# A change to a kernel

A Trainium2 kernel in raw Bass. Each change is traced through the code before it is run; then its result is given, and at the end why.

## The inputs

From the reference program:

~~~python
D_MODEL = 1024
BATCH = 1
SEQ = 256
DEPTH = 2
HEAD_DIM = 64
MOBA_HEADS = (D_MODEL // 2) // HEAD_DIM
MOBA_WIDTH = MOBA_HEADS * HEAD_DIM
DIFF_HEADS = (D_MODEL // 2) // (2 * HEAD_DIM)
DIFF_V_DIM = 2 * HEAD_DIM
DIFF_WIDTH = DIFF_HEADS * DIFF_V_DIM
MIX_WIDTH = MOBA_WIDTH + DIFF_WIDTH
IN_WIDTH = 3 * MOBA_WIDTH + 3 * DIFF_WIDTH
MOBA_BLOCK = 256
MOBA_TOPK = 3
MOBA_Q_CHUNK = 64
DENSE_Q_BLOCK = 128
ROPE_THETA = 500000.0
ROPE_DIM = HEAD_DIM // 4
D_FF = -(-(8 * D_MODEL) // (3 * 256)) * 256
N_MOD = 6
EPS = 1e-6
N_MEM = 256
D_MIX = D_MODEL
SB_HEADS = 8
SB_HEAD_DIM = (D_MIX // 2) // SB_HEADS
SB_WIDTH = SB_HEADS * SB_HEAD_DIM
SB_BLOCK = 128
RET_HEADS = 4
RET_HEAD_DIM = (D_MIX // 2) // RET_HEADS
RET_WIDTH = RET_HEADS * RET_HEAD_DIM
RET_CHUNK = 128
ROPE_BASE = 10000.0
IN_COLS = 3 * SB_WIDTH + 4 * RET_WIDTH
XA_HEADS = 4
XA_HEAD_DIM = D_MODEL // XA_HEADS
PEER_HEADS = 8
PEER_NKEYS = 128
PEER_N_EXPERTS = PEER_NKEYS * PEER_NKEYS
PEER_DQ = 256
def setup_inputs(seed=0):
    out = dict(first_inputs(seed))
    for name, value in second_inputs(seed + 1).items():
        if name != "x":
            out[name + "_2"] = value
    return out
def setup_inputs(seed=0):
    import zlib
    import numpy as np
    out = dict(_drawn_inputs(seed))
    spreads = {}
    factors = {'norm_mix': 3.203,
     'moba_q_norm': 5.181,
     'moba_k_norm': 5.237,
     'moba_out_norm': 3.075,
     'diff_q_norm': 4.977,
     'diff_k_norm': 4.772,
     'diff_subln': 3.96,
     'norm_ffn': 3.014,
     'mix_norm_2': 3.706,
     'sb_norm_2': 4.706,
     'ret_norm_2': 6.039,
     'xa_norm_2': 8.0,
     'mem_norm_2': 8.0,
     'peer_norm_2': 10.475,
     'final_norm_2': 31.993}
    for name, (base, spread) in spreads.items():
        noise = np.random.default_rng([zlib.crc32(name.encode()), seed]).standard_normal(out[name].shape)
        drawn = base * np.exp(spread * noise) if base else spread * noise
        out[name] = __import__('jax').numpy.asarray(drawn.astype(out[name].dtype))
    for name, factor in factors.items():
        out[name] = (out[name] * factor).astype(out[name].dtype)
    return out
~~~

## The kernel

This version passes the check below. Parts that the changes do not touch are left out, as marked.

~~~python
import math
from contextlib import ExitStack
import numpy as np
import concourse.bass as bass
from concourse import mybir
P = 128
F32 = mybir.dt.float32
F32R = mybir.dt.float32r
U32 = mybir.dt.uint32
BF16 = mybir.dt.bfloat16
F16 = mybir.dt.float16
I32 = mybir.dt.int32
# ... lines 13 to 15 left out
S = 256
# ... lines 17 to 20 left out
UN = 2048
# ... lines 22 to 33 left out
    def mark(self, key):
        self.n += self.by
        if not self.known:
            self.value[key] = self.n
        return self.sem, self.by
    def at(self, key):
        return self.sem, self.value[key] if self.known else 1
    def has(self, key):
        return key in self.value
# ... lines 43 to 48 left out
class Halves:
    def __init__(self, x):
        v = x.rearrange("p (c h n) -> p c h n", h=2, n=256)
        self.both, self.hi, self.lo = x, v[:, :, 0], v[:, :, 1]
# ... lines 53 to 55 left out
    def wait_ge(self, sem, value):
        if self.past.get(sem, 0) < value:
            self.past[sem] = value
            self.e.wait_ge(sem, value)
class Banks:
    def __init__(self):
        self.where, self.held, self.turn = {}, {}, 0
    def rewind(self):
        self.held, self.turn = {}, 0
    def take(self, key, b):
        if b is None:
            b = 4 + self.turn % 4
            self.turn += 1
        before = self.held.get(b)
        self.held[b] = key
        self.where[key] = b
        return b, before
    def pair(self, key):
        self.turn += self.turn % 2
        b = 4 + self.turn % 4
        self.turn += 2
        before = [self.held.get(b), self.held.get(b + 1)]
        self.held[b] = self.held[b + 1] = key
        self.where[key] = b
        return b, before
# ... lines 81 to 110 left out
    ffn = []
# ... lines 112 to 128 left out
def program(nc, a, out):
# ... lines 130 to 137 left out
    def at(name, off, n, dt):
        return nc.alloc_sbuf_tensor_at(name, [P, n], dt, offset=base + off)
# ... lines 140 to 142 left out
    HT = Halves(at("ht", 57344, 2 * UN, F32R)[:, :])
    OH = [[at(f"oh0{i}", 73728 + 4 * (29696 + 1024 * i), 2048, F16) for i in range(3)],
          [at("oh1a", 65536, 2048, F16), at("oh1b", 65536 + 4096, 2048, F16)]]
# ... lines 146 to 151 stand in the diff
    IOTAH = at("iotah", 204800 + 4 * 1888, 128, F16)
    PS = ctx.enter_context(nc.psum_tensor("banks", [P, 4096], F32))
    bank = [PS[:, i * 512:(i + 1) * 512] for i in range(8)]
    banks = Banks()
    def psum(key):
        return bank[banks.where.get(key, 0)]
# ... lines 158 to 161 left out
    def pair(x):
        return x.rearrange("p (c n) -> p c n", n=256)
    def ag(o, n):
        return AG[:, o:o + n]
# ... lines 166 to 169 left out
    IDN = SM[:, 0:128]
# ... lines 171 to 177 left out
    GQ = SM[:, 1232:1240]
    NLAM = SM[:, 1952:1954]
    ONES = SM[:, 1240:1368]
    NHALF = SM[:, 1368:1400]
# ... lines 182 to 187 stand in the diff
    LEAD = [ag(o, UN) for o in (13312, 15360, 17408, 2048, 4096, 11264, 22528, 24576)]
    XA = ag(0, 2048)
# ... lines 190 to 198 left out
    ROPE = ag(10496, 512)
    PRQ, PRV, QKT, PR, PTR, OO = 13312, 17408, 19456, 23552, 25088, 26624
    LAMB = ag(21504, 512)
    XN2 = ag(2048, 2048)
    CST, DT, TN = 6144, 7168, 8704
    SBQ, SBK, RQ, RK, RT = 8960, 9984, 11008, 12032, 13056
    SBV, RV, SRG, RING, OO2, KT, VM = 15104, 16128, 17152, 18176, 21248, 23296, 25344
    QTX, PB, PTB = 8960, 13056, 14592
    QT, KY, SC = 13312, 17408, 19456
    TV, TIU, TIF, BV, BP, AF, BF = (23552 + 512 * i for i in range(7))
    E1, E2, RP, II, SS = 27136, 29184, 31232, 31744, 32512
    def gcols(l, i):
        return COLS[:, l * 64 + 24 + i * 8:l * 64 + 32 + i * 8]
# ... lines 212 to 230 left out
    first, n = {}, 0
    for name, count in stages:
        first[name] = n
# ... lines 234 to 241 left out
    before = {x: ends[y] for x, y in zip(chain[1:] + ["end"], chain)}
# ... lines 243 to 250 left out
    d_kv, d_k2, d_keys = signal("kv_in", 16), signal("in_const2", 16), signal("in_keys", 16)
# ... lines 252 to 254 left out
    unit, hi_read, turned, scored, valued, modsum, gated = (signal(x) for x in (
        "pe_unit", "pe_hi_read", "pe_turned", "pe_scored", "pe_valued", "pe_modsum", "pe_gated"))
    hi, took_a, squared, part_hi, a_set, a_soft = (signal(x) for x in (
        "act_hi", "act_took", "act_squared", "act_part_hi", "act_setup", "act_soft"))
    lo, took_v, part_lo, mac, v_set, normal, v_soft, roped_v, top, hot = (signal(x) for x in (
        "dve_lo", "dve_took", "dve_part_lo", "dve_mod", "dve_setup", "dve_norm", "dve_soft", "dve_rope", "dve_top",
        "dve_hot"))
    inv, p_add, p_keep, p_mul = (signal(x) for x in ("pool_inverse", "pool_add", "pool_keep", "pool_mul"))
    kv_scratch = [nc.dram_tensor(f"kvs{l}", [P, 4096], F32, kind="Internal").ap() for l in range(DEPTH)]
    scratch = nc.dram_tensor("xs", [2 * P, D], F32, kind="Internal").ap()
# ... lines 265 to 267 left out
    def fence(on, stage):
# ... lines 269 to 276 stand in the diff
    prior = dict(zip(chain[1:], chain))
    def added(on, stage, i):
        if stage[0] in ("mix1", "ffn"):
            on.wait_ge(*(p_add if i < 2 else normal).at((*stage, "x", i)))
        else:
            on.wait_ge(*took_v.at(("y", *stage, i)))
# ... lines 283 to 288 left out
    def region(on, l, u):
# ... lines 290 to 296 stand in the diff
            on.wait_ge(*took_v.at(("top", l, 1)))
# ... lines 298 to 300 left out
    def tensor(e, on):
        used = [0]
        def evicted(held):
            if took_a.has(held):
                on.wait_ge(*took_a.at(held))
            if took_v.has(held):
                on.wait_ge(*took_v.at(held))
        def clear(key, b=None):
            b, held = banks.take(key, b)
            evicted(held)
            return b
        def warm(name, n, b=7):
            clear(("warm", *name), b)
            on.wait_ge(*d_const.at(0))
            for _ in range(n):
                e.matmul(bank[b][:, 0:256], IDN, SM[:, 0:256], start=True, stop=True)
        def modulation(l, part, b=None, between=None):
# ... lines 318 to 332 left out
        def gate_row(l, g, bs=(None, None), part=(0, 1)):
            on.wait_ge(*mac.at((l, 1 + g, 7)))
            for q in part:
                b = clear(("mg", l, g, q), bs[q])
                e.matmul(bank[b][:, :], ONES, MACC[l, 1 + g][:, g * 1024 + q * 512:g * 1024 + (q + 1) * 512], start=True,
                         stop=True).then_inc(*modsum.mark((l, "gate", g, q)))
        def take():
            k = used[0]
# ... lines 341 to 359 stand in the diff
            for n in range(2):
                for q in range(8):
                    m = e.matmul(bank[b + n][:, 0:256], w[:, q, c[n]], M.hi[:, q], start=False, stop=q == 7,
# ... lines 363 to 383 stand in the diff
            for n in range(2):
# ... lines 385 to 389 left out
        def b_unit(keys, M, half, ready, b=(None, None), between=None):
            k = take()
            if half == 0:
                for t in range(2):
# ... lines 394 to 400 stand in the diff
                        e.matmul(psum(keys[t])[:, :], M.hi[:, half * 4 + q, o], h[:, q, :], start=half == 0 and q == 0,
                                 stop=False, skip_group_check=True)
# ... lines 403 to 408 left out
            for t in range(2):
                for q in range(4):
                    o = slice(t * 128, (t + 1) * 128)
# ... lines 412 to 418 stand in the diff
            def high(i):
                if opens:
# ... lines 421 to 430 left out
            def low(i):
# ... lines 432 to 435 left out
                if i == 3:
                    m.then_inc(*unit.mark(k))
                elif closes:
                    m.then_inc(*unit.mark(("y", *stage, i)))
# ... lines 440 to 445 stand in the diff
            for i in range(4):
                high(i)
            on.wait_ge(*lo.at(k))
            for i in range(4):
                low(i)
        def turn(name, q, src, dg, b=None):
            b = clear((*name, q), b)
            for k in range(2):
                for t in range(2):
                    o = bank[b][:, k * 256 + t * 128:k * 256 + t * 128 + 128]
                    x = src[:, t * 1024 + (2 * q + k) * 128:t * 1024 + (2 * q + k + 1) * 128]
                    if dg is None:
                        m = e.transpose(o, x, IDN)
# ... lines 459 to 464 stand in the diff
                turn(name, q, src, dg)
        def first_mixer(l):
# ... lines 467 to 505 left out
                def rows(n, h, first, count):
                    return AG[64 * (h % 2):64 * (h % 2) + 64, QKT + n * 1024 + h // 2 * 256 + first:][:, 0:count]
# ... lines 508 to 554 left out
            def fill(f):
# ... lines 556 to 562 stand in the diff
                else:
# ... lines 564 to 572 left out
            project(("o1", l), ("mix1", l), OO)
# ... lines 574 to 582 stand in the diff
                    for q in (2, 3):
                        out_part(name, o, q, 4 + q if stage == ("mix1", 0) else None)
        def feed_forward(l):
            name = ("ffn", l)
            modulation(l, 1, None, lambda q: gate_row(l, 1, (0, 1), (q,)))
            turn_all(name, XA, DG[0])
# ... lines 589 to 608 stand in the diff
                    k = AG[p0:p0 + 64, SBK + c * 256 + (i > 1) * 128:][:, 0:128]
# ... lines 610 to 647 left out
            def retention_values(h):
# ... lines 649 to 657 left out
                e.matmul(bank[3][:, o], w[:, 128:256], v[0], start=True, stop=False)
# ... lines 659 to 665 stand in the diff
                    a_unit(("r", l, i - 6), HT, ready)
# ... lines 667 to 685 left out
                if i == 13:
                    retention_values(2)
# ... lines 688 to 702 stand in the diff
# ... lines 703 to 718 left out
            def values(h):
# ... lines 720 to 723 left out
                for i in range(2):
                    for j in range(2):
                        m = e.matmul(bank[b][:, i * 256:(i + 1) * 256], ag(VM + j * 1024 + h * 256 + i * 128, 128),
# ... lines 727 to 733 stand in the diff
# ... lines 734 to 748 left out
            project(2)
# ... lines 750 to 761 stand in the diff
                    on.wait_ge(*took_v.at(("pq", l, h)))
                    on.wait_ge(*d_keys.at(l))
                    for t in range(2):
                        for p in range(2):
                            m = e.matmul(bank[b][:, (t * 2 + p) * 128:(t * 2 + p + 1) * 128],
# ... lines 767 to 772 stand in the diff
                B = w[:, 1024:2048].rearrange("p (c t j) -> p c t j", t=8, c=2)
                b = clear(("hot", l, half, g), 4 * half + g % 4)
                on.wait_ge(*hot.at((l, half, g)))
# ... lines 776 to 793 left out
                def between():
                    for g in due:
                        gate(0, g)
# ... lines 797 to 799 left out
            for v in range(64):
# ... lines 801 to 803 left out
                if v == 31:
# ... lines 805 to 811 stand in the diff
# ... lines 812 to 815 left out
    def scalar(e, on):
        at, used = [0], [0]
        def upto(k):
            while at[0] <= min(k, total - 1):
# ... lines 820 to 826 left out
                e.activation(whi(j), slot[u][0], ACT.Copy).then_inc(*hi.mark(j))
        def take():
            k = used[0]
# ... lines 830 to 838 stand in the diff
                e.activation(junk[:, (i % 2) * 512:(i % 2 + 1) * 512], src[:, i * 512:(i + 1) * 512], ACT.Square,
                             scale=1.0 / 32, accum_out=ss[:, i:i + 1]).then_inc(*squared.mark((*name, i)))
        def turn_scaled(key, scale, M, free):
            on.wait_ge(*turned.at(key))
            free()
# ... lines 844 to 850 stand in the diff
            on.wait_ge(*unit.at(k))
            e.copy(pair(dst), parts(key)[0]).then_inc(*took_a.mark(key))
# ... lines 853 to 869 left out
        def copy(dst, key, ready):
            ready()
            e.copy(dst, psum(key)[:, :]).then_inc(*took_a.mark(key))
# ... lines 873 to 876 left out
        def softmax(key, spans, scales, dst, st):
            on.wait_ge(*v_soft.at((*key, "nb")))
            for i, (c0, c1) in enumerate(spans):
                nb, sm = ST[:, st + 3 * i + 1:st + 3 * i + 2], ST[:, st + 3 * i + 2:st + 3 * i + 3]
                e.activation(dst[:, c0:c1], psum(key)[:, c0:c1], ACT.Exp, bias=nb, scale=scales[i],
                             accum_out=sm).then_inc(*took_a.mark(key))
# ... lines 883 to 890 left out
        last_h = [0]
        def first_mixer(l):
            name = ("mix1", l)
            def since():
                if l:
                    fence(on, name)
# ... lines 897 to 915 left out
            for nb in range(6):
# ... lines 917 to 923 left out
                for t in range(2):
# ... lines 925 to 931 stand in the diff
                            *squared.mark(key))
# ... lines 933 to 1004 left out
            def since():
                fence(on, name)
# ... lines 1007 to 1033 left out
        def second_mixer(l):
# ... lines 1035 to 1041 stand in the diff
                key = ("sb", l, h)
# ... lines 1043 to 1052 left out
            def sticks(h):
                key = ("sb", l, h)
                on.wait_ge(*scored.at(("stick", l, h)))
                e.activation(ag(RING + (h % 3) * 768, 384), psum(key)[:, 0:384], ACT.Exp).then_inc(*took_a.mark(key))
            os = [ag(OO2 + t * 1024, 1024) for t in range(2)]
# ... lines 1058 to 1079 stand in the diff
                    logits(i - 2)
# ... lines 1081 to 1097 left out
        def cross(l):
# ... lines 1099 to 1115 stand in the diff
                if h >= 2:
                    on.wait_ge(*valued.at(("xo", l, h - 2)))
# ... lines 1118 to 1144 left out
        def peer(l):
# ... lines 1146 to 1160 stand in the diff
                else:
                    region(on, l, 0)
                    apart(ag(0, 512), ("a", l, 0), k)
                if i:
# ... lines 1165 to 1171 stand in the diff
                    on.wait_ge(*unit.at(mm1 if v < 2 else mm1 + v - 1))
# ... lines 1173 to 1214 left out
    def vector(e, on):
        at, used = [0], [0]
# ... lines 1217 to 1259 left out
        def take():
            k = used[0]
            used[0] += 1
            upto(k + 1)
            return k
        def inverse(name, slot_):
            c = 16 * slot_
            on.wait_ge(*squared.at((*name, 3)))
            e.scalar_tensor_tensor(ST[:, c + 4:c + 6], ST[:, c:c + 4:2], EPS, ST[:, c + 1:c + 4:2], ALU.add,
                                   ALU.add).then_inc(*normal.mark((*name, "sum")))
        def diag(name, slot_, free, between=lambda: None):
            inverse(name, slot_)
            between()
            on.wait_ge(*inv.at(name))
            on.wait_ge(*d_const.at(0))
            free()
            for i in range(2):
                e.tensor_scalar(DG[slot_][:, i * 128:(i + 1) * 128], IDN, ST[:, 16 * slot_ + 6 + i:16 * slot_ + 7 + i],
# ... lines 1278 to 1288 stand in the diff
                *part_lo.mark(key))
# ... lines 1290 to 1307 left out
        def add(stage, gate):
            late = []
            for i in range(4):
# ... lines 1311 to 1316 left out
                l, c, g = gate
# ... lines 1318 to 1326 stand in the diff
            for t in range(2):
# ... lines 1328 to 1332 left out
        def head_scale(name, os, n, d, col):
            rs = ST[:, col + 2 * n:col + 4 * n]
            on.wait_ge(*inv.at(name))
            for t in range(2):
                o = os[t].rearrange("p (n d) -> p n d", n=n)
# ... lines 1338 to 1344 stand in the diff
                e.tensor_reduce(ST[:, st + 3 * i:st + 3 * i + 1], psum(key)[:, c0:c1], X, ALU.max).then_inc(
# ... lines 1346 to 1355 stand in the diff
                rest((*name, q), g, HT)
        def first_mixer(l):
            name = ("mix1", l)
            v8 = lambda x: x.rearrange("p (n d) -> p n d", n=8)
            def since():
                if l:
                    fence(on, name)
# ... lines 1363 to 1367 left out
            def rope(n):
# ... lines 1369 to 1381 left out
                    e.tensor_scalar(QS[:, x:x + 16], rs, 0.125, None, ALU.mult).then_inc(*roped_v.mark((l, n, "scale")))
                    e.tensor_scalar(QN[:, x:x + 16], rs, -0.125, None, ALU.mult).then_inc(*roped_v.mark((l, n, "scale")))
                else:
                    for t in range(2):
                        e.tensor_tensor(q[:, t], q[:, t], rs[:, t * 8:(t + 1) * 8].unsqueeze(2).broadcast_to([P, 8, 64]),
# ... lines 1387 to 1393 stand in the diff
# ... lines 1394 to 1423 left out
                def ready():
                    if i >= 4:
                        on.wait_ge(*turned.at(("pt", l, i - 4)))
                    since()
# ... lines 1428 to 1504 left out
            def since():
                fence(on, name)
# ... lines 1507 to 1530 left out
        def second_mixer(l):
# ... lines 1532 to 1540 stand in the diff
                key = ("ret", l, h)
                on.wait_ge(*scored.at(key))
                on.wait_ge(*p_mul.at(("r", l, 3)))
# ... lines 1544 to 1551 stand in the diff
                    w = ag(RING + (h % 3) * 768, 768)
# ... lines 1553 to 1571 left out
                e.tensor_reduce(mu[:, t * 4:t * 4 + 4], raw[t], X, ALU.add).then_inc(*normal.mark(("o2", l, "sum")))
            out_parts(("o2", l), l, (0, 1))
            on.wait_ge(*normal.at(("o2", l, "sum")))
            e.tensor_scalar(mu, mu, 1.0 / 128, None, ALU.mult).then_inc(*normal.mark(("o2", l, "mu")))
# ... lines 1576 to 1597 left out
        def cross(l):
# ... lines 1599 to 1605 stand in the diff
                def ready():
                    if h >= 3:
# ... lines 1608 to 1614 stand in the diff
                e.reciprocal(ri, sm).then_inc(*v_soft.mark(("xr", l, h)))
                on.wait_ge(*v_soft.at(("xr", l, h)))
# ... lines 1617 to 1619 left out
            def values(h):
# ... lines 1621 to 1623 left out
                e.tensor_tensor(MT.lo[:, c], pair(psum(key)[:, :]), MT.hi[:, c].bitcast(F32), ALU.subtract).then_inc(
                    *took_v.mark(key))
# ... lines 1626 to 1632 stand in the diff
# ... lines 1633 to 1783 left out
        def gate_step(l, half, due, new):
            for g in new:
                one_hot(l, half, g)
            for g in due:
# ... lines 1788 to 1798 stand in the diff
# ... lines 1799 to 1803 left out
# ... lines 1804 to 1809 stand in the diff
# ... lines 1810 to 1932 left out
        used[0] = 4
# ... lines 1934 to 1946 left out
    def gpsimd(e, on):
        def inverse(name, slot_):
            c = 16 * slot_
            on.wait_ge(*v_set.at("ones"))
            on.wait_ge(*normal.at((*name, "sum")))
            e.tensor_tensor(ST[:, c + 6:c + 8], ST[:, c + 4:c + 6], NHALF[:, 0:2], ALU.pow).then_inc(*inv.mark(name))
# ... lines 1953 to 1975 left out
        def second_mixer(l):
            inverse(("mix2", l), 0)
            sinc, cosc = ag(CST + 512, 512), ag(CST, 512)
            def rotary(i):
# ... lines 1980 to 1989 left out
                e.tensor_tensor(dst, dst, m2, ALU.add).then_inc(*p_mul.mark(("r", l, i)))
            def keep(x, key):
# ... lines 1992 to 1997 stand in the diff
# ... lines 1998 to 2028 left out
        at, used = [0], [0]
# ... lines 2030 to 2048 left out
        def take():
            k = used[0]
            used[0] += 1
            upto(k + 1)
            return k
# ... lines 2054 to 2158 left out
    for engine in (tensor, scalar, vector, gpsimd, sync):
# ... lines 2160 to 2174 left out
    inv = np.float32(500000.0) ** (-np.arange(0, 16, 2, dtype=np.float32) / np.float32(16))
# ... lines 2176 to 2250 left out
~~~

## The check

Each version is built for the chip and then run in the instruction-level simulator with its race detector on. The run must end, and the outputs must be finite and agree with the reference within bounds. A version can fail by a data race, a semaphore race, a deadlock, NaN or inf, wrong values, a read of memory that it has not written, or a refusal by the build. The simulator fills memory that was never written with NaN and refuses most reads of bytes that still belong to an earlier tile.

## Change 1, to the kernel above

~~~diff
--- before.py
+++ after.py
@@ -146,6 +146,7 @@
     AG = at("big", 73728, 32768, F32)
     HID = Halves(at("hid", 73728 + 4 * 30720, 2048, F32R)[:, :])
     MT = Halves(at("mt", 73728 + 4 * 28672, 4096, F32R)[:, :])
+    RAWT = Halves(at("rawt", 73728 + 4 * 4096, 4096, F32R)[:, :])
     SM = at("small", 204800, 2000, F32)
     IDNB = at("idnb", 204800 + 4 * 1888, 128, BF16)
     MASKB = at("maskb", 204800 + 4 * 1816, 128, BF16)
@@ -182,6 +183,8 @@
     ST = SM[:, 1400:1880]
     QS, QN = ST[:, 224:256], ST[:, 256:288]
     DG = [SM[:, 256:512], SM[:, 512:768]]
+    ROWS = DG[1].unsqueeze(1).broadcast_to([P, 2, 256])
+    RMS, SCALES = ST[:, 6:8], ST[:, 8:12]
     GATE = [ag(2048 + 1024 * g, 1024) for g in range(2)]
     MACC = {(l, c): ag(4096 if (l, c) in ((0, 2), (1, 1)) else 6144, 2048) for l in range(DEPTH) for c in range(3)}
     SIDE = [ag(13312, UN), ag(15360, UN)]
@@ -269,8 +272,11 @@
         on.wait_ge(*lo.at(min(before[stage] + 1, total - 1)))
         if stage == ("mix2", 0):
             on.wait_ge(*d_kvout[1].at(1))
-    def normed(on, name, q):
-        on.wait_ge(*(part_lo if name[0] in ("mix1", "ffn") else took_v).at((*name, q)))
+    def normed(on, name, c):
+        if name[0] in ("mix1", "ffn"):
+            on.wait_ge(*part_lo.at((*name, c // 2)))
+        else:
+            on.wait_ge(*took_v.at((*name, c // 2) if c % 2 else (*name, c // 2, "even")))
     def shifts(l, part):
         o = l * 32 + part * 16
         return MODC[:, o:o + 8], MODC[:, o + 8:o + 16]
@@ -290,7 +296,7 @@
         if u < 12:
             for t in range(2):
                 on.wait_ge(*d_spill[t].at(l))
-            normed(on, ("peer", l), 3)
+            normed(on, ("pn", l), 7)
         if u >= 26:
             on.wait_ge(*scored.at(("ps", l, 7)))
         if u >= 38:
@@ -341,19 +347,19 @@
             used[0] += 1
             on.wait_ge(*hi.at(k))
             return k
-        def wide_unit(key, M, ready, between=None):
+        def wide_unit(key, M, ready, between=None, head=False):
             k = take()
             b, held = banks.pair(key)
             h, w = whi(k).rearrange("p (k n) -> p k n", k=8), wlo(k).rearrange("p (k n) -> p k n", k=8)
             c = [slice(n * 128, (n + 1) * 128) for n in range(2)]
-            for n in range(2):
-                evicted(held[n])
-                for q in range(8):
-                    if n == 0 and q % 2 == 0:
-                        ready(q // 2)
-                    m = e.matmul(bank[b + n], h[:, q, c[n]], M.both[:, q * 512:(q + 1) * 512], start=q == 0, stop=False,
-                                 skip_group_check=True)
-                if n == 0 and between is not None:
+            for n, q in ((n, q) for q in range(8) for n in range(2)) if head else ((n, q) for n in range(2) for q in range(8)):
+                if q == 0:
+                    evicted(held[n])
+                if n == 0:
+                    ready(q)
+                m = e.matmul(bank[b + n], h[:, q, c[n]], M.both[:, q * 512:(q + 1) * 512], start=q == 0, stop=False,
+                             skip_group_check=True)
+                if (n, q) == (0, 7) and between is not None:
                     between()
             m.then_inc(*hi_read.mark(k))
             on.wait_ge(*lo.at(k))
@@ -363,21 +369,20 @@
                                  skip_group_check=True)
             m.then_inc(*unit.mark(k))
             return k
-        def a_unit(key, M, ready, between=None, b=None):
+        def a_unit(key, M, ready, between=None, b=None, head=False):
             k = take()
             b = clear(key, b)
             h, w = whi(k).rearrange("p (k n) -> p k n", k=8), wlo(k).rearrange("p (k n) -> p k n", k=8)
             o = [bank[b][:, n * 256:(n + 1) * 256] for n in range(2)]
             c = [slice(n * 128, (n + 1) * 128) for n in range(2)]
-            for n in range(2):
-                for q in range(8):
-                    if n == 0 and q % 2 == 0:
-                        ready(q // 2)
-                    e.matmul(o[n], h[:, q, c[n]], M.hi[:, q], start=n == 0 and q == 0, stop=False,
+            for n, q in ((n, q) for q in range(8) for n in range(2)) if head else ((n, q) for n in range(2) for q in range(8)):
+                if n == 0:
+                    ready(q)
+                e.matmul(o[n], h[:, q, c[n]], M.hi[:, q], start=n == 0 and q == 0, stop=False,
+                         skip_group_check=True)
+                m = e.matmul(o[n], h[:, q, c[n]], M.lo[:, q], start=False, stop=False,
                              skip_group_check=True)
-                    m = e.matmul(o[n], h[:, q, c[n]], M.lo[:, q], start=False, stop=False,
-                                 skip_group_check=True)
-                if n == 0 and between is not None:
+                if (n, q) == (0, 7) and between is not None:
                     between()
             m.then_inc(*hi_read.mark(k))
             on.wait_ge(*lo.at(k))
@@ -394,7 +399,7 @@
                     clear(keys[t], b[t])
             h, w = whi(k).rearrange("p (k n) -> p k n", k=4), wlo(k).rearrange("p (k n) -> p k n", k=4)
             for pair in range(2):
-                ready(2 * half + pair)
+                ready(4 * half + 2 * pair + 1)
                 for t in range(2):
                     for q in (2 * pair, 2 * pair + 1):
                         o = slice(t * 128, (t + 1) * 128)
@@ -412,7 +417,7 @@
                     m = e.matmul(psum(keys[t])[:, :], M.hi[:, half * 4 + q, o], w[:, q, :], start=False,
                                  stop=half == 1 and q == 3, skip_group_check=True)
             m.then_inc(*unit.mark(k))
-        def c_unit(stage, M, o, opens, closes, ready):
+        def c_unit(stage, M, o, opens, closes, ready, between=None):
             k = take()
             h, w = whi(k).rearrange("p (k n) -> p k n", k=2), wlo(k).rearrange("p (k n) -> p k n", k=2)
             ready()
@@ -440,6 +445,8 @@
             if closes:
                 on.wait_ge(*lo.at(k))
                 for i in range(4):
+                    if i == 3 and between is not None:
+                        between()
                     high(i)
                     low(i)
                 return
@@ -459,6 +466,17 @@
                     else:
                         m = e.matmul(o, x, dg[:, t * 128:(t + 1) * 128], start=True, stop=True)
             m.then_inc(*turned.mark((*name, q)))
+        def turn_rows(name, t):
+            for q in range(4):
+                if t == 0:
+                    clear((*name, q))
+                added(on, prior[name], 2 * t + q // 2)
+                for k in range(2):
+                    c = 2 * q + k
+                    m = e.transpose(psum((*name, q))[:, k * 256 + t * 128:k * 256 + t * 128 + 128],
+                                    XA[:, t * 1024 + c * 128:t * 1024 + (c + 1) * 128], IDN)
+                if t:
+                    m.then_inc(*turned.mark((*name, q)))
         def turn_all(name, src, dg):
             on.wait_ge(*normal.at((*name, "diag")))
             for q in range(4):
@@ -556,7 +574,7 @@
                 if f < 4:
                     def ready(q):
                         normed(on, ("m", l), q)
-                        if q % 2:
+                        if q % 4 == 3:
                             step(f * n)
                     b_unit([("V", l, f // 2, t) for t in range(2)], MT, f % 2, ready, b=(2, 3),
                            between=None if l else lambda: step(f * n + 1))
@@ -574,9 +592,9 @@
         def out_part(name, o, q, b=None):
             on.wait_ge(*normal.at((*name, "scaled", q // 2)))
             turn(name, q, ag(o, 2048), None, b)
-        def project(name, stage, o):
+        def project(name, stage, o, between=None):
             for i in range(4):
-                c_unit(stage, HT, i * 2, i == 0, i == 3, lambda: normed(on, name, i))
+                c_unit(stage, HT, i * 2, i == 0, i == 3, lambda: normed(on, name, 2 * i + 1), between)
                 if i == 1:
                     if stage == ("mix1", 0):
                         gate_row(0, 0, (4, 5))
@@ -589,20 +607,25 @@
             def down(i):
                 c_unit(name, HID, (i % 2) * 2, i == 0, i == 10, lambda: on.wait_ge(*part_lo.at(("hid", l, i))))
             for i in range(11):
-                wide_unit(("g", l, i), HT, lambda q: normed(on, name, q))
+                wide_unit(("g", l, i), HT, lambda q: normed(on, name, q), head=i == 0)
                 wide_unit(("u", l, i), HT, lambda q: normed(on, name, q))
                 if i:
                     down(i - 1)
             down(10)
         def second_mixer(l):
             name = ("mix2", l)
-            warm(name, 6 if l else 9)
-            turn_all(name, XA, DG[0])
+            if l == 0:
+                turn_rows(name, 0)
+            turn_rows(name, 1)
             def ready(q):
                 normed(on, name, q)
+            def rows():
+                b = clear(("rows", l), 0)
+                on.wait_ge(*normal.at((*name, "diag")))
+                e.matmul(bank[b][:, 0:256], ONES, DG[0], start=True, stop=True).then_inc(*turned.mark(("rows", l)))
             def logits(h):
                 b = clear(("sb", l, h), 2 + h % 2)
-                on.wait_ge(*took_a.at(("f", l, 2 * (h // 4) + 1)))
+                on.wait_ge(*took_v.at(("f", l, 2 * (h // 4) + 1)))
                 p0, c = 64 * (h % 2), h // 2
                 for i in range(3):
                     q = AG[p0:p0 + 64, SBQ + c * 256 + (i > 0) * 128:][:, 0:128]
@@ -659,7 +682,9 @@
                 e.matmul(bank[3][:, o], w[:, 256:384], v[1], start=False, stop=True).then_inc(*valued.mark(("ret", l, h)))
             for i in range(14):
                 if i < 4:
-                    a_unit(("f", l, i), HT, ready)
+                    a_unit(("f", l, i), HT, ready, head=i == 0)
+                    if i == 1:
+                        rows()
                 elif i < 6:
                     b_unit([("sv", l, t) for t in range(2)], HT, i - 4, ready)
                 elif i < 10:
@@ -688,15 +713,14 @@
                     retention_values(3)
             out_part(("o2", l), OO2, 0)
             out_part(("o2", l), OO2, 1)
-            project(("o2", l), ("mix2", l), OO2)
+            project(("o2", l), ("mix2", l), OO2, lambda: turn_rows(("x", l), 0))
         def cross(l):
             name = ("x", l)
-            warm(name, 6)
-            turn_all(name, XA, DG[0])
+            turn_rows(name, 1)
             def memory():
                 on.wait_ge(*d_kv.at(l))
             def query(h):
-                wide_unit(("xq", l, h), HT, lambda q: normed(on, name, q))
+                wide_unit(("xq", l, h), HT, lambda q: normed(on, name, q), head=h == 0)
             def score(h):
                 b = clear(("xs", l, h))
                 on.wait_ge(*took_v.at(("xq", l, h)))
@@ -727,7 +751,8 @@
                                      pt[:, j * 256:(j + 1) * 256], start=j == 0, stop=j == 1, skip_group_check=True)
                 m.then_inc(*valued.mark(("xo", l, h)))
             def project(h):
-                c_unit(name, MT, h * 2, h == 0, h == 3, lambda: on.wait_ge(*took_v.at(("xo", l, h))))
+                c_unit(name, MT, h * 2, h == 0, h == 3, lambda: on.wait_ge(*took_v.at(("xo", l, h))),
+                       lambda: turn_rows(("peer", l), 0))
             query(0)
             query(1)
             score(0)
@@ -750,12 +775,17 @@
             project(3)
         def peer(l):
             name = ("peer", l)
-            warm(name, 6)
-            turn_all(name, XA, DG[0])
+            turn_rows(name, 1)
             def ready(q):
-                normed(on, name, q)
+                normed(on, ("pn", l), q)
+            def turn_normed(q):
+                on.wait_ge(*took_a.at(("xn", l, 1)))
+                turn(("pn", l), q, XN2, None, (q + 1) % 4)
             for i in range(9):
-                wide_unit(("pq", l, i) if i < 8 else ("a", l, 0), HT, ready)
+                if i < 8:
+                    wide_unit(("pq", l, i), RAWT, lambda q: normed(on, name, q), head=i == 0)
+                else:
+                    wide_unit(("a", l, 0), HT, ready)
                 if i:
                     h = i - 1
                     b = clear(("ps", l, h), h % 4)
@@ -767,6 +797,8 @@
                                          ag(QT + (2 * h + p) * 256 + t * 128, 128), ag(KY + (2 * h + p) * 128, 128),
                                          start=True, stop=True)
                     m.then_inc(*scored.mark(("ps", l, h)))
+                for q in {1: (0, 1, 2), 2: (3,)}.get(i, ()):
+                    turn_normed(q)
             def gate(half, g):
                 w = OH[half][g % len(OH[half])]
                 A = w[:, 0:1024].rearrange("p (t i) -> p t i", t=8)
@@ -805,7 +837,8 @@
                     while plan.left():
                         for g in plan.step(1)[0]:
                             gate(1, g)
-                c_unit(name, HT, (v % 2) * 2, v == 0, v == 63, lambda: on.wait_ge(*part_lo.at(("w", l, v))))
+                c_unit(name, HT, (v % 2) * 2, v == 0, v == 63, lambda: on.wait_ge(*part_lo.at(("w", l, v))),
+                       None if l else lambda: turn_rows(("mix2", 1), 0))
         for l in range(DEPTH):
             first_mixer(l)
             feed_forward(l)
@@ -830,9 +863,9 @@
             used[0] += 1
             upto(k + 1)
             return k
-        def squares(name, slot_, src, junk, ready):
+        def squares(name, slot_, src, junk, ready, part=range(4)):
             ss = ST[:, 16 * slot_:16 * slot_ + 4]
-            for i in range(4):
+            for i in part:
                 ready(i)
                 if i >= 2:
                     on.wait_ge(*squared.at((*name, i - 2)))
@@ -844,7 +877,7 @@
             for k in range(2):
                 c = 2 * key[-1] + k
                 e.activation(M.hi[:, c], psum(key)[:, k * 256:(k + 1) * 256], ACT.Copy,
-                             scale=scale[:, c:c + 1]).then_inc(*took_a.mark(key))
+                             scale=scale[:, c:c + 1]).then_inc(*took_a.mark(key if k else (*key, "even")))
         def split(dst, src, key):
             e.activation(dst, pair(src), ACT.Copy).then_inc(*part_hi.mark(key))
         def apart(dst, key, k):
@@ -925,7 +958,7 @@
                     key = ("q", l, nb, t)
                     on.wait_ge(*unit.at(k))
                     if nb < 4:
-                        normed(on, name, 3)
+                        normed(on, name, 7)
                         if nb:
                             on.wait_ge(*roped_v.at((l, nb - 1, "ss", t)))
                         e.activation(TMP[:, t * 512:(t + 1) * 512], psum(key)[:, :], ACT.Square).then_inc(
@@ -1035,7 +1068,9 @@
             name = ("mix2", l)
             def since():
                 fence(on, name)
-            squares(name, 0, XA, XN2[:, 0:1024], lambda i: (since(), added(on, prior[name], i)))
+            def square(part):
+                squares(name, 0, XA, XN2[:, 0:1024], lambda i: (since(), added(on, prior[name], i)), part)
+            square((0, 1))
             for q in range(4):
                 turn_scaled((*name, q), gcols(l, 0), HT, lambda: on.wait_ge(*unit.at(last_h[0])))
             def logits(h):
@@ -1058,22 +1093,25 @@
             sqs = [XN2[:, 512:1024], XN2[:, 1024:1536]]
             for i in range(14):
                 k = take()
+                if i == 0:
+                    square((2, 3))
+                if i == 1:
+                    on.wait_ge(*turned.at(("rows", l)))
+                    e.copy(DG[1], psum(("rows", l))[:, 0:256]).then_inc(*took_a.mark(("rows", l)))
                 on.wait_ge(*unit.at(k))
                 since()
-                if i < 4:
-                    key = ("f", l, i)
-                    e.activation(ag((SBQ, SBK)[i % 2] + (i // 2) * 512, 512), psum(key)[:, :], ACT.Copy,
-                                 scale=1.0 if i % 2 else 0.125).then_inc(*took_a.mark(key))
-                elif 6 <= i < 10:
+                if 6 <= i < 10:
                     key = ("r", l, i - 6)
                     if i >= 8:
                         on.wait_ge(*p_mul.at(("r", l, i - 8)))
                     e.copy(ag(RT + (i % 2) * 1024, 512), psum(key)[:, :]).then_inc(*took_a.mark(key))
-                elif i % 2:
+                elif i >= 4 and i % 2:
                     what, to, func = {5: ("sv", SBV, ACT.Copy), 11: ("rv", RV, ACT.Copy), 13: ("rg", SRG, ACT.Silu)}[i]
                     for t in range(2):
                         key = (what, l, t)
-                        e.activation(ag(to + t * 512, 512), psum(key)[:, :], func).then_inc(*took_a.mark(key))
+                        on.wait_ge(*inv.at(name))
+                        e.activation(ag(to + t * 512, 512), psum(key)[:, :], func, scale=RMS[:, t:t + 1]).then_inc(
+                            *took_a.mark(key))
                 if 3 <= i < 11:
                     sticks(i - 3)
                 if 2 <= i < 10:
@@ -1099,17 +1137,23 @@
             name = ("x", l)
             def since():
                 fence(on, name)
-            squares(name, 0, XA, XN2[:, 0:1024], lambda i: (since(), added(on, prior[name], i)))
+            def square(part):
+                squares(name, 0, XA, XN2[:, 0:1024], lambda i: (since(), added(on, prior[name], i)), part)
+            square((0, 1))
             for q in range(4):
                 turn_scaled((*name, q), gcols(l, 2), HT, lambda: on.wait_ge(*unit.at(last_h[0])))
             def query(h):
                 k = take()
+                if h == 0:
+                    square((2, 3))
                 key = ("xq", l, h)
                 since()
                 apart(ag(QTX + h * 512, 512), key, k)
                 last_h[0] = k
             def score(h):
-                softmax(("xs", l, h), ((0, 256), (256, 512)), (0.0625, 0.0625), ag(PB + (h % 3) * 512, 512), 40 + 6 * h)
+                on.wait_ge(*normal.at((*name, "scales")))
+                softmax(("xs", l, h), ((0, 256), (256, 512)), (SCALES[:, 0:1], SCALES[:, 1:2]),
+                        ag(PB + (h % 3) * 512, 512), 40 + 6 * h)
             def turn_weights(h):
                 key = ("xt", l, h)
                 on.wait_ge(*turned.at(key))
@@ -1146,15 +1190,29 @@
             name = ("peer", l)
             def since():
                 fence(on, name)
-            squares(name, 0, XA, XN2[:, 0:1024], lambda i: (since(), added(on, prior[name], i)))
+            def square(part):
+                squares(name, 0, XA, XN2[:, 0:1024], lambda i: (since(), added(on, prior[name], i)), part)
+            square((0, 1))
             for q in range(4):
-                turn_scaled((*name, q), gcols(l, 4), HT, lambda: on.wait_ge(*unit.at(last_h[0])))
+                turn_scaled((*name, q), gcols(l, 4), RAWT, since)
+            def rows_normed():
+                on.wait_ge(*inv.at(name))
+                on.wait_ge(*squared.at((*name, 3)))
+                for t in range(2):
+                    e.activation(XN2[:, t * 1024:(t + 1) * 1024], XA[:, t * 1024:(t + 1) * 1024], ACT.Copy,
+                                 scale=RMS[:, t:t + 1]).then_inc(*took_a.mark(("xn", l, t)))
             def exponent():
                 g = ag(II, 768).rearrange("p (t w k) -> p t w k", t=2, w=3)[:, :, 2]
                 on.wait_ge(*top.at((l, "soft")))
                 e.activation(g, g, ACT.Exp).then_inc(*a_soft.mark(("gate", l)))
             for i in range(9):
                 k = take()
+                if i == 0:
+                    square((2, 3))
+                if i == 1:
+                    rows_normed()
+                for q in {2: (0, 1, 2), 3: (3,)}.get(i, ()):
+                    turn_scaled(("pn", l, q), gcols(l, 4), HT, lambda: on.wait_ge(*unit.at(last_h[0])))
                 since()
                 if i < 8:
                     apart(ag(QT + i * 512, 512), ("pq", l, i), k)
@@ -1165,7 +1223,9 @@
                     key = ("ps", l, i - 1)
                     on.wait_ge(*scored.at(key))
                     since()
-                    e.copy(ag(SC + (i - 1) * 512, 512), psum(key)[:, :]).then_inc(*took_a.mark(key))
+                    for t in range(2):
+                        e.activation(ag(SC + (i - 1) * 512 + t * 256, 256), psum(key)[:, t * 256:(t + 1) * 256], ACT.Copy,
+                                     scale=RMS[:, t:t + 1]).then_inc(*took_a.mark(key))
             def split_weights(v):
                 if v < 64:
                     on.wait_ge(*took_v.at(("hot", l, v // 32, 31)))
@@ -1278,11 +1338,12 @@
                                 None, ALU.mult).then_inc(*normal.mark((*name, "diag")))
         def rest(key, scale, M):
             ps = psum(key)
-            on.wait_ge(*took_a.at(key))
             for k in range(2):
+                part = key if k else (*key, "even")
                 c = 2 * key[-1] + k
+                on.wait_ge(*took_a.at(part))
                 e.scalar_tensor_tensor(M.lo[:, c], ps[:, k * 256:(k + 1) * 256], scale[:, c:c + 1],
-                                       M.hi[:, c].bitcast(F32), ALU.mult, ALU.subtract).then_inc(*took_v.mark(key))
+                                       M.hi[:, c].bitcast(F32), ALU.mult, ALU.subtract).then_inc(*took_v.mark(part))
         def split(M, c, src, key):
             on.wait_ge(*part_hi.at(key))
             e.tensor_tensor(M.lo[:, c:c + 2], pair(src), M.hi[:, c:c + 2].bitcast(F32), ALU.subtract).then_inc(
@@ -1318,9 +1379,9 @@
                 on.wait_ge(*took_v.at(("mg", l, c, 1)))
                 e.tensor_tensor(TMP[:, i * 512:(i + 1) * 512], psum(key)[:, :], g[:, (i % 2) * 512:(i % 2 + 1) * 512],
                                 ALU.mult).then_inc(*took_v.mark(key))
-            for i in (2, 3) if gate is not None else ():
-                xs = ag(1024 + (i % 2) * 512, 512)
-                on.wait_ge(*took_v.at(("y", *stage, i)))
+                if i < 2:
+                    continue
+                on.wait_ge(*took_v.at(key))
                 e.tensor_tensor(xs, TMP[:, i * 512:(i + 1) * 512], xs, ALU.add).then_inc(*normal.mark((*stage, "x", i)))
         def head_sums(name, sqs, n, d, col):
             ss = ST[:, col:col + 2 * n]
@@ -1338,7 +1399,6 @@
                 e.tensor_tensor(o, o, rs[:, t * n:(t + 1) * n].unsqueeze(2).broadcast_to([P, n, d]),
                                 ALU.mult).then_inc(*normal.mark((*name[:2], "scaled", name[2])))
         def maxima(key, spans, scale, st, ready):
-            many = not isinstance(scale, float)
             on.wait_ge(*scored.at(key))
             ready()
             for i, (c0, c1) in enumerate(spans):
@@ -1346,10 +1406,7 @@
                     *v_soft.mark((*key, "max")))
             m3 = ST[:, st:st + 3 * len(spans)].rearrange("p (t j) -> p t j", j=3)
             on.wait_ge(*v_soft.at((*key, "max")))
-            if many:
-                e.tensor_tensor(m3[:, :, 1], m3[:, :, 0], scale, ALU.mult).then_inc(*v_soft.mark((*key, "nb")))
-            else:
-                e.tensor_scalar(m3[:, :, 1], m3[:, :, 0], -scale, None, ALU.mult).then_inc(*v_soft.mark((*key, "nb")))
+            e.tensor_tensor(m3[:, :, 1], m3[:, :, 0], scale, ALU.mult).then_inc(*v_soft.mark((*key, "nb")))
         def out_parts(name, l, qs):
             g = COLS[:, l * 64 + 16:l * 64 + 24] if name[0] == "o1" else gcols(l, 1)
             for q in qs:
@@ -1387,7 +1444,7 @@
                                         ALU.mult).then_inc(*roped_v.mark((l, n, "n")))
                     on.wait_ge(*roped_v.at((l, n, "n")))
                 on.wait_ge(*v_set.at("rope"))
-                normed(on, name, 3)
+                normed(on, name, 7)
                 e.tensor_tensor(ra, q[:, :, :, 0:16], wide(0, 16), ALU.mult).then_inc(*roped_v.mark((l, n, "r")))
                 e.tensor_tensor(rb[:, :, :, 0:8], q[:, :, :, 8:16], wide(16, 24), ALU.mult).then_inc(
                     *roped_v.mark((l, n, "r")))
@@ -1532,9 +1589,16 @@
             name = ("mix2", l)
             def since():
                 fence(on, name)
-            diag(name, 0, since)
             for q in range(4):
                 rest((*name, q), gcols(l, 0), HT)
+            def first(i):
+                key = ("f", l, i)
+                on.wait_ge(*took_a.at(("rows", l)))
+                on.wait_ge(*unit.at(n0 + i))
+                since()
+                e.scalar_tensor_tensor(ag((SBQ, SBK)[i % 2] + (i // 2) * 512, 512).rearrange("p (n c) -> p n c", n=2),
+                                       pair(psum(key)[:, :]), 1.0 if i % 2 else 0.125, ROWS, ALU.mult,
+                                       ALU.mult).then_inc(*took_v.mark(key))
             os = [ag(OO2 + t * 1024, 1024) for t in range(2)]
             sqs = [XN2[:, 512:1024], XN2[:, 1024:1536]]
             def weights(h):
@@ -1544,8 +1608,14 @@
                 on.wait_ge(*d_k2.at(l))
                 e.tensor_tensor(ag(RT + h * 384, 384), psum(key)[:, 0:384], ag(DT + h * 384, 384), ALU.mult).then_inc(
                     *took_v.mark(key))
+            n0 = used[0]
             for i in range(14):
                 take()
+                if i == 0:
+                    diag(name, 0, since)
+                if 1 <= i < 4:
+                    for j in (0, 1) if i == 1 else (i,):
+                        first(j)
                 if 2 <= i < 10:
                     h = i - 2
                     key = ("sb", l, h)
@@ -1599,7 +1669,6 @@
             name = ("x", l)
             def since():
                 fence(on, name)
-            diag(name, 0, since)
             for q in range(4):
                 rest((*name, q), gcols(l, 2), HT)
             def score(h):
@@ -1608,7 +1677,7 @@
                         on.wait_ge(*turned.at(("xt", l, h - 3)))
                     since()
                 p, st = ag(PB + (h % 3) * 512, 512), 40 + 6 * h
-                maxima(("xs", l, h), ((0, 256), (256, 512)), 0.0625, st, ready)
+                maxima(("xs", l, h), ((0, 256), (256, 512)), SCALES[:, 2:4], st, ready)
                 sm = ST[:, st:st + 6].rearrange("p (t j) -> p t j", t=2)[:, :, 2]
                 ri = ST[:, 136 + 2 * h:138 + 2 * h]
                 on.wait_ge(*took_a.at(("xs", l, h)))
@@ -1626,7 +1695,12 @@
             def query(h):
                 joined(ag(QTX + h * 512, 512), ("xq", l, h))
             take()
-            take()
+            inverse(name, 0)
+            take()
+            on.wait_ge(*inv.at(name))
+            e.tensor_scalar(SCALES[:, 0:2], RMS, 0.0625, None, ALU.mult).then_inc(*normal.mark((*name, "scales")))
+            e.tensor_scalar(SCALES[:, 2:4], RMS, -0.0625, None, ALU.mult).then_inc(*normal.mark((*name, "scales")))
+            on.wait_ge(*normal.at((*name, "scales")))
             query(0)
             query(1)
             score(0)
@@ -1788,11 +1862,10 @@
                 weigh(l, half, g)
         def peer(l):
             name = ("peer", l)
-            diag(name, 0, lambda: fence(on, name))
+            for q in range(4):
+                rest((*name, q), gcols(l, 4), RAWT)
             if l == 0:
                 e.tensor_copy(IOTAH[:, :], IOTA).then_inc(*v_set.mark("iota"))
-            for q in range(4):
-                rest((*name, q), gcols(l, 4), HT)
             steps, spent = selection(l), [0.0]
             def some(us):
                 us += spent[0]
@@ -1804,6 +1877,10 @@
                 spent[0] = min(us, 0.0)
             for i in range(9):
                 take()
+                if i == 0:
+                    inverse(name, 0)
+                for q in {2: (0, 1, 2), 3: (3,)}.get(i, ()):
+                    rest(("pn", l, q), gcols(l, 4), HT)
                 if i:
                     joined(ag(QT + (i - 1) * 512, 512), ("pq", l, i - 1))
                     some(3.0 if i > 1 else 0.0)
@@ -1992,6 +2069,11 @@
                 v = x.rearrange("p (a n) -> p a n", a=3)[:, 0:3:2]
                 e.affine_select(out=v, in_=v, compare_op=ALU.is_gt, fill=0.0, base=0, pattern=[[0, 2], [1, 128]],
                                 channel_multiplier=-1).then_inc(*p_keep.mark(key))
+            on.wait_ge(*took_a.at(("rows", l)))
+            on.wait_ge(*d_k2.at(l))
+            for table in (sinc, cosc):
+                e.tensor_tensor(pair(table), pair(table), ROWS, ALU.mult).then_inc(*p_mul.mark(("tables", l)))
+            on.wait_ge(*p_mul.at(("tables", l)))
             for i in range(14):
                 if 6 <= i < 10:
                     rotary(i - 6)
~~~

### Trace

1. The hunks in order.
- `RAWT` at AG columns 4096..8191; `ROWS` (view of `DG[1]`), `RMS` = ST 6:8, `SCALES` = ST 8:12.
- `normed` takes a chunk 0..7, with "even" keys on `took_v`; `region` waits on "pn".
- `wide_unit`/`a_unit`: call `ready(q)` for each chunk, optional `head` order. `b_unit`: ready index 4·half+2·pair+1. `c_unit`: `between` before i==3.
- `turn_rows` transposes raw XA in two halves; `warm` and `turn_all` leave mix2, x and peer.
- mix2: "rows" matmul in bank 0, `first` on the vector engine, tables scaled on gpsimd, RMS as activation scale.
- cross: SCALES in softmax. peer: RAWT queries, normalised "pn" transposes, scaled SC.
- `turn_scaled`/`rest` signal each half; `add` merges its loop; `maxima` keeps only the tensor scale.

2. Shapes of `ROWS`. `ONES` against `DG[0]` gives [128, 256] in bank 0, each column the rms inverse of one token. ACT copies it to `DG[1]`; broadcast to [P,2,256] it matches `pair(psum(key))`, 512 columns as 2×256 tokens. `first` has one PSUM input and one SBUF input, legal on VectorE. The gpsimd table products touch only SBUF, so the no-PSUM rule of the Trainium skill's PSUM page is kept.

3. `head` order in `a_unit`: (n0,q0) has start=True, then (n1,q0) start=False in the same bank. Does n1 add to old data? The start clears the bits of the whole 2 KiB bank, so the first n1 write overwrites; later starts do not occur. In `wide_unit` each bank has its own start at q==0 and `evicted(held[n])` runs there for both n.

4. Chunk indices. `b_unit` half 0 calls 1, 3; half 1 calls 5, 7. Odd values map to full keys 0..3, and `q % 4 == 3` fires at 3 and 7, once a half as `q % 2` did. mix1/ffn use `part_lo` c//2, 0..3. An even chunk needs the "even" key, which `rest` marks for k=0 after `took_a` of that half; the hi half is therefore written as well. The "m" writer is not printed.

5. `turn_rows` at t=0: four `clear` calls take all of banks 4..7, and no other clear falls before t=1, because `between` sits in the closing `c_unit` and the next stage opens with `turn_rows(name, 1)`. Columns: q=0,1 read 0..511 and wait on `added` 0; q=2,3 read 512..1023 and wait on 1. Outputs y 0..2 are issued before `between`, and each of 0..2 has its own increment, so the wait on y 0 and 1 needs nothing from i==3. For peer 0 into mix2 1, the reload of XA before the add is not printed.

6. Mix2 waits, as a possible cycle. Scalar i=0: take, `square((2,3))`, wait unit f0. Vector: four `rest`, take, `diag` (needs squared 3 and gpsimd `inv`). Tensor: f0, f1, then `rows` waits on diag. Scalar i=1 copies DG[1] after rows; vector i=1 runs `first(0)`, `first(1)`. `b_unit` at i=4 takes the banks of f0 and f1, and `took_v.has` covers the new keys. `logits(0)` waits f1, `logits(4)` waits f3, made at vector i=3. No edge returns to an earlier point.

7. Tables: gpsimd waits took_a rows and `d_k2.at(l)`, multiplies both, and waits on its last mark before the rotary. RT stays raw, so queries and keys are each scaled once. sv, rv and rg have tokens on partitions and use `RMS[:, t:t+1]` after `inv`.

8. ST reuse. Slot 0 uses 0:4, 4:6, 6:8; SCALES 8:12 lies below slot 1 at 16. Can the inverse of x overwrite RMS before rg at i=13 reads it? It follows squared x 3, issued on scalar after rg; the PSUM page gives ScalarE a strict FIFO queue. Squares of peer overwrite ST 0:4 after scalar waited "scales", which follows the vector's read of the sums for x.

9. Cross: vector takes, runs inverse, takes, then writes SCALES and waits; scalar supplied squared 3 in `query(0)` before its wait on the unit. `maxima` multiplies two [P,2] operands. The diff and MoBA callers are not printed; QS/QN show the tensor form.

10. RAWT in peer. It overlaps CST and DT of mix2: the gpsimd user of CST is followed by vector (`p_mul` r 3), which reads DT, and then by tensor before `turned`; scalar waits on `turned`. The later owners, u = 8..15 of `ag(u*512)`, write only after a unit newer than pq 7, and tensor is in order, so the reads are finished. Each RAWT chunk is written by both engines before `normed` passes.

11. Peer banks: ps 0 in 0; pn 0..2 in 1..3 at i=1; ps 1 in bank 1 waits took of pn 0, done at i=2 on scalar and vector ahead of pq 2 and pq 1. pn 3 goes to bank 0 after ps 0 is copied at scalar i=1; ps 4 evicts it. HT is free after the last xq unit, which `last_h` names. `rows_normed` waits squared 3 before overwriting the junk in XN2. XA is overwritten at i=8 only after `normed(("pn"), 7)`, which follows the reads of XA by tensor and scalar, and after the `d_spill` waits in `region`.

12. The half signals: ACT marks "even" and then reads columns 256..511 of a bank, while VectorE `rest` may start on columns 0..255 of it. Is that a conflict? The PSUM page says ScalarE-read with VectorE-read of one bank and quadrant collides on silicon, disjoint columns included. Before, `on.wait_ge(*took_a.at(key))` kept the two apart; now nothing printed does. The bytes are disjoint and both accesses are reads, so no value can be stale by ordering. Whether the check's race detector counts read against read cannot be settled from the lines, so this remains the open point.

13. `add`: the merged loop uses `xs`, whose definition falls in unprinted lines of the same loop. The product waits on its own key before the sum. IOTAH is written after `rest`, hence after tensor's earlier work.

14. Weighing: no missing write, cycle or wrong scale appears. The riskiest new access is the even-half read beside ACT's odd-half read in one bank; for data it is closed by `on.wait_ge(*took_a.at(part))`, and for bank sharing by nothing. RAWT is closed by the unit wait in `apart`. The forecast is a pass, with a bank conflict as the main alternative.

Verdict before the run: it passes the check (chance of passing: 66 in 100).

### Result

The version failed with a data race.

~~~text
PsumBankConflict: PSUM bank conflict (core 0): DVE READ(banks) and the earlier Activation READ(banks) both use PSUM bank 4, partitions 0-31, and nothing orders them: the earlier instruction is Activation instruction #8 and engine DVE is only synchronized with Activation instructions through #7.
Prior Instruction I-1119 : ACT Activation out=[dt.float32r@mt_60_set+512:[[4096, 128], [1, 256]]] in=[dt.float32@banks_set+2304:[[4096, 128], [1, 256]], 0, dt.float32@small_62_set+1073:[[2000, 128], [1, 1]], 0] func=ActivationFunctionType.Copy  update:S[act_took]++1
Current Instruction I-4902 : DVE TensorScalarPtr wait:S[act_took]>=1 out=[dt.float32r@mt_60_set+256:[[4096, 128], [1, 256]]] in=[dt.float32@banks_set+2048:[[4096, 128], [1, 256]], dt.float32@small_62_set+1072:[[2000, 128], [1, 1]], dt.float32@mt_60_set:[[4096, 128], [1, 256]]] op0=AluOpType.mult reverse0=False op1=AluOpType.subtract reverse1=False apply_transpose=False is_tensor_scalar_addr=False is_scalar_tensor_tensor=True is_tensor_tensor_scan=False negate_second_output=False  update:S[dve_took]++1
~~~

## Trying a fix

Step 12 found it. Activation #8 reads bank 4 at column 2304; the DVE read at 2048 waits only for `act_took` >= 1, the "even" mark, and is synchronized through #7. A repair must order every first-half `rest` read after Activation's odd-half read; one wait inside `rest` serves all callers.

~~~diff
--- before.py
+++ after.py
@@ -1339,8 +1339,8 @@
         def rest(key, scale, M):
             ps = psum(key)
+            on.wait_ge(*took_a.at(key))
             for k in range(2):
                 part = key if k else (*key, "even")
                 c = 2 * key[-1] + k
-                on.wait_ge(*took_a.at(part))
                 e.scalar_tensor_tensor(M.lo[:, c], ps[:, k * 256:(k + 1) * 256], scale[:, c:c + 1],
                                        M.hi[:, c].bitcast(F32), ALU.mult, ALU.subtract).then_inc(*took_v.mark(part))
~~~

The mark of `key` is on Activation's second read of the bank, so both VectorE reads now follow both Activation reads, for HT, MT and RAWT alike. The separate `took_v` marks and chunk waits stay, and no count changes. Activation never waits on `rest` between its two halves, so no cycle is added. The remaining risk is a fault hidden behind this early one, in the raw transposes, the RAWT lifetime or unprinted callers; it keeps the chance moderate. Chance of passing: 70 in 100.

The patched version passed the check.

The run confirms that the patched version passes the check; it was not run on a chip. The patch cures the fault and adds no order beyond what two readers of one bank need. The try's "A repair must order every first-half `rest` read after Activation's odd-half read" says too much: the pair needs an order, and an odd-half read that waited for VectorE's even-half read would also keep the two apart. It gives up VectorE's start on the even half during ScalarE's odd-half read. The `(*key, "even")` mark on `took_a` remains, but no printed line waits on it now, while its `took_v` counterpart still hands chunks to TensorE singly. No other printed place needs mending.

## Why change 1 failed

The rule that decides the case goes by bank and quadrant: the message states it, and the Trainium skill's PSUM page lists ScalarE-read with VectorE-read as a colliding pair. Before the change, the single wait on `took_a.at(key)` ahead of the loop in `rest` covered both ScalarE reads.

The results on a chip would be at risk: that page measures a `PSUM_COLLISION` and mostly wrong data for readers whose accesses overlap.

The trace in hindsight. Step 12 found the pair and the removed wait, then left them open: "Whether the check's race detector counts read against read cannot be settled from the lines". The PSUM page that the step itself cites counts two reads at disjoint columns. Its sentence "no value can be stale by ordering" misses the point, because colliding readers mostly get wrong data. The even wait releases VectorE just as ScalarE goes on to the odd half, so the conflict sat on the ordinary path.

Step 14 repeated the error: it called the data side closed by `on.wait_ge(*took_a.at(part))`, said that nothing closes the bank sharing, and still forecast a pass.

Step 10 also named "u = 8..15 of `ag(u*512)`" as later owners, a mapping that no printed line gives. The patched version passed, so the check found no second fault behind the first.

To carry over. When a change splits a completion signal so that a second engine may start on half of a PSUM bank, check whether the first engine is still accessing the other half; ScalarE and VectorE reads of one bank and quadrant need an order even at disjoint columns.
